# Attention pipeline on the tensor engine: where the wait on evacuated attention outputs (s_att) sits between turning the probabilities and the value matmuls

A Trainium2 kernel in raw Bass, reviewed for correctness before it was run.

## The reference

~~~python
import math
import jax, jax.numpy as jnp
from jax import lax
import numpy as np
D_MODEL = 2048
BATCH = 1
SEQ = 256
DEPTH = 1
BRANCH_W = D_MODEL // 2
N_BRANCHES = 3
CONV_A_WIDTH = 31
ATT_PATTERNS = ((128, 1), (512, 4), (2048, 16))
ATT_GROUPS = len(ATT_PATTERNS)
ATT_HEADS = 8
ATT_HEAD_DIM = BRANCH_W // ATT_HEADS
ATT_W = ATT_GROUPS * ATT_HEADS * ATT_HEAD_DIM
ATT_BLOCK = 128
CONV_C_WIDTH = 3
OFF_Q = 2 * BRANCH_W
OFF_K = OFF_Q + ATT_W
OFF_V = OFF_K + ATT_W
OFF_C = OFF_V + ATT_W
OFF_G = OFF_C + 3 * BRANCH_W
N_IN = OFF_G + N_BRANCHES * D_MODEL
MOE_EXPERTS = 64
MOE_TOPK = 8
MOE_GROUPS = 8
MOE_TOPK_GROUPS = 4
MOE_FFN = D_MODEL // 8
MOE_SHARED_FFN = MOE_FFN
MOE_ROUTED_SCALE = 2.5
MOE_BLOCK = 128
LN_EPS = 1e-5
NEG_INF = -1e30
kernel_name = "hybrid_gated_conformer_dilated_shortconv_moe"
def layer_norm(x, g, b):
    xf = x.astype(jnp.float32)
    mu = jnp.mean(xf, axis=-1, keepdims=True)
    xc = xf - mu
    var = jnp.mean(xc * xc, axis=-1, keepdims=True)
    return (xc * lax.rsqrt(var + LN_EPS) * g + b).astype(x.dtype)
def causal_depthwise_conv(x, w):
    taps = w.shape[0]
    return lax.conv_general_dilated(
        x, w[:, None, :].astype(x.dtype), window_strides=(1,), padding=[(taps - 1, 0)],
        dimension_numbers=("NWC", "WIO", "NWC"), feature_group_count=x.shape[-1])
def dilated_window_attention(q, k, v, dilation, span):
    B, S, H, dh = q.shape
    L = S // dilation
    nb = -(-L // ATT_BLOCK)
    Lp = nb * ATT_BLOCK
    def classes(t):
        t = t.reshape(B, L, dilation, H, dh).transpose(0, 2, 3, 1, 4)
        return jnp.pad(t, ((0, 0), (0, 0), (0, 0), (0, Lp - L), (0, 0)))
    def band(t):
        t = jnp.pad(t, ((0, 0), (0, 0), (0, 0), (ATT_BLOCK, 0), (0, 0)))
        t = t.reshape(B, dilation, H, nb + 1, ATT_BLOCK, dh)
        return jnp.concatenate([t[:, :, :, :-1], t[:, :, :, 1:]], axis=-2)
    qb = classes(q).reshape(B, dilation, H, nb, ATT_BLOCK, dh)
    kb = band(classes(k))
    vb = band(classes(v))
    qi = jnp.arange(ATT_BLOCK)[:, None]
    ki = jnp.arange(2 * ATT_BLOCK)[None, :]
    dist = ATT_BLOCK + qi - ki
    key_pos = (jnp.arange(nb)[:, None, None] - 1) * ATT_BLOCK + ki[None]
    valid = (dist >= 0) & (dist <= span) & (key_pos >= 0)
    s = jnp.einsum("brhnqd,brhnkd->brhnqk", qb, kb,
                   preferred_element_type=jnp.float32) * (dh ** -0.5)
    s = jnp.where(valid, s, NEG_INF)
    lse = jax.nn.logsumexp(s, axis=-1)
    p = jnp.exp(s - lse[..., None]).astype(v.dtype)
    o = jnp.einsum("brhnqk,brhnkd->brhnqd", p, vb)
    o = o.reshape(B, dilation, H, Lp, dh)[:, :, :, :L].transpose(0, 3, 1, 2, 4).reshape(B, S, H, dh)
    lse = lse.reshape(B, dilation, H, Lp)[..., :L].transpose(0, 3, 1, 2).reshape(B, S, H)
    return o, lse
def token_mixer(x, w_in, conv_a_w, conv_a_b, ln_a_g, ln_a_b, conv_c_w, w_branch, w_out):
    B, S, _ = x.shape
    u = x @ w_in
    a_in, q, k, v, c_in, g_in = jnp.split(u, [OFF_Q, OFF_K, OFF_V, OFF_C, OFF_G], axis=-1)
    a_val, a_gate = jnp.split(a_in, 2, axis=-1)
    a = a_val * jax.nn.sigmoid(a_gate)
    a = causal_depthwise_conv(a, conv_a_w) + conv_a_b
    a = jax.nn.silu(layer_norm(a, ln_a_g, ln_a_b))
    shp = (B, S, ATT_GROUPS, ATT_HEADS, ATT_HEAD_DIM)
    q, k, v = q.reshape(shp), k.reshape(shp), v.reshape(shp)
    outs, lses = [], []
    for g, (window, dilation) in enumerate(ATT_PATTERNS):
        o, lse = dilated_window_attention(q[:, :, g], k[:, :, g], v[:, :, g], dilation, window // dilation)
        outs.append(o)
        lses.append(lse)
    wgt = jax.nn.softmax(jnp.stack(lses, axis=0), axis=0).astype(x.dtype)
    att = jnp.einsum("gbsh,gbshd->bshd", wgt, jnp.stack(outs, axis=0)).reshape(B, S, BRANCH_W)
    cb, cc, ch = jnp.split(c_in, 3, axis=-1)
    c = cb * causal_depthwise_conv(cc * ch, conv_c_w)
    proj = jnp.einsum("nbsc,ncd->nbsd", jnp.stack([a, att, c], axis=0), w_branch)
    gates = jax.nn.sigmoid(g_in).reshape(B, S, N_BRANCHES, D_MODEL)
    merged = jnp.einsum("bsnd,nbsd->bsd", gates, proj)
    return merged @ w_out
def route(h, router_w, router_bias):
    T = h.shape[0]
    logits = jnp.dot(h, router_w, preferred_element_type=jnp.float32)
    scores = jax.nn.sigmoid(logits)
    choice = scores + router_bias.astype(jnp.float32)
    grp = choice.reshape(T, MOE_GROUPS, MOE_EXPERTS // MOE_GROUPS)
    grp_score = lax.top_k(grp, 2)[0].sum(-1)
    _, top_grp = lax.top_k(grp_score, MOE_TOPK_GROUPS)
    grp_mask = (top_grp[..., None] == jnp.arange(MOE_GROUPS)).any(axis=-2)
    expert_mask = jnp.repeat(grp_mask, MOE_EXPERTS // MOE_GROUPS, axis=-1)
    _, idx = lax.top_k(jnp.where(expert_mask, choice, NEG_INF), MOE_TOPK)
    w = jnp.take_along_axis(scores, idx, axis=-1)
    w = w / jnp.sum(w, axis=-1, keepdims=True) * MOE_ROUTED_SCALE
    return idx, w
def moe(h, router_w, router_bias, w_gate, w_up, w_down, ws_gate, ws_up, ws_down):
    T, D = h.shape
    idx, wts = route(h, router_w, router_bias)
    TK = T * MOE_TOPK
    flat_e = idx.reshape(-1).astype(jnp.int32)
    flat_t = jnp.broadcast_to(jnp.arange(T, dtype=jnp.int32)[:, None], (T, MOE_TOPK)).reshape(-1)
    flat_w = wts.reshape(-1)
    order = jnp.argsort(flat_e)
    e_s, t_s, w_s = flat_e[order], flat_t[order], flat_w[order]
    counts = jnp.bincount(flat_e, length=MOE_EXPERTS).astype(jnp.int32)
    padded = (counts + MOE_BLOCK - 1) // MOE_BLOCK * MOE_BLOCK
    start = jnp.cumsum(counts) - counts
    pend = jnp.cumsum(padded)
    pstart = pend - padded
    dest = pstart[e_s] + (jnp.arange(TK, dtype=jnp.int32) - start[e_s])
    n_pad = -(-TK // MOE_BLOCK) * MOE_BLOCK + MOE_EXPERTS * MOE_BLOCK
    nb = n_pad // MOE_BLOCK
    row_tok = jnp.full((n_pad,), T, jnp.int32).at[dest].set(t_s)
    row_w = jnp.zeros((n_pad,), h.dtype).at[dest].set(w_s.astype(h.dtype))
    blk_expert = jnp.clip(jnp.searchsorted(pend, jnp.arange(nb, dtype=jnp.int32) * MOE_BLOCK, side="right"),
                          0, MOE_EXPERTS - 1)
    hp = jnp.concatenate([h, jnp.zeros((1, D), h.dtype)], axis=0)
    def step(acc, blk):
        tok, w, e = blk
        xb = hp[tok]
        y = (jax.nn.silu(xb @ w_gate[e]) * (xb @ w_up[e])) @ w_down[e]
        return acc.at[tok].add(y * w[:, None]), None
    acc, _ = lax.scan(step, jnp.zeros((T + 1, D), h.dtype),
                      (row_tok.reshape(nb, MOE_BLOCK), row_w.reshape(nb, MOE_BLOCK), blk_expert))
    shared = (jax.nn.silu(h @ ws_gate) * (h @ ws_up)) @ ws_down
    return acc[:T] + shared
def setup_inputs(seed: int = 0) -> dict:
    key = jax.random.key(seed)
    ks = jax.random.split(key, 21)
    L, D, F = DEPTH, D_MODEL, MOE_FFN
    beta = (8.0 * DEPTH) ** -0.25
    def nrm(k, shape, scale):
        return jax.random.normal(k, shape, jnp.float32) * scale
    return {
        "x": nrm(ks[0], (BATCH, SEQ, D), 1.0),
        "w_in": nrm(ks[1], (L, D, N_IN), D ** -0.5),
        "conv_a_w": nrm(ks[2], (L, CONV_A_WIDTH, BRANCH_W), CONV_A_WIDTH ** -0.5),
        "conv_a_b": nrm(ks[3], (L, BRANCH_W), 0.01),
        "ln_a_g": 1.0 + nrm(ks[4], (L, BRANCH_W), 0.01),
        "ln_a_b": nrm(ks[5], (L, BRANCH_W), 0.01),
        "conv_c_w": nrm(ks[6], (L, CONV_C_WIDTH, BRANCH_W), CONV_C_WIDTH ** -0.5),
        "w_branch": nrm(ks[7], (L, N_BRANCHES, BRANCH_W, D), BRANCH_W ** -0.5),
        "w_out": nrm(ks[8], (L, D, D), D ** -0.5 * beta),
        "ln1_g": 1.0 + nrm(ks[9], (L, D), 0.01),
        "ln1_b": nrm(ks[10], (L, D), 0.01),
        "router_w": nrm(ks[11], (L, D, MOE_EXPERTS), D ** -0.5),
        "router_bias": nrm(ks[12], (L, MOE_EXPERTS), 0.01),
        "w_gate": nrm(ks[13], (L, MOE_EXPERTS, D, F), D ** -0.5),
        "w_up": nrm(ks[14], (L, MOE_EXPERTS, D, F), D ** -0.5),
        "w_down": nrm(ks[15], (L, MOE_EXPERTS, F, D), F ** -0.5 * beta),
        "ws_gate": nrm(ks[16], (L, D, MOE_SHARED_FFN), D ** -0.5),
        "ws_up": nrm(ks[17], (L, D, MOE_SHARED_FFN), D ** -0.5),
        "ws_down": nrm(ks[18], (L, MOE_SHARED_FFN, D), MOE_SHARED_FFN ** -0.5 * beta),
        "ln2_g": 1.0 + nrm(ks[19], (L, D), 0.01),
        "ln2_b": nrm(ks[20], (L, D), 0.01),
    }
def reference(x, w_in, conv_a_w, conv_a_b, ln_a_g, ln_a_b, conv_c_w, w_branch, w_out,
              ln1_g, ln1_b, router_w, router_bias, w_gate, w_up, w_down,
              ws_gate, ws_up, ws_down, ln2_g, ln2_b):
    alpha = (2.0 * DEPTH) ** 0.25
    B, S, D = x.shape
    for l in range(DEPTH):
        mix = token_mixer(x, w_in[l], conv_a_w[l], conv_a_b[l], ln_a_g[l], ln_a_b[l],
                          conv_c_w[l], w_branch[l], w_out[l])
        x = layer_norm(alpha * x + mix, ln1_g[l], ln1_b[l])
        ffn = moe(x.reshape(B * S, D), router_w[l], router_bias[l], w_gate[l], w_up[l], w_down[l],
                  ws_gate[l], ws_up[l], ws_down[l]).reshape(B, S, D)
        x = layer_norm(alpha * x + ffn, ln2_g[l], ln2_b[l])
    return x
_drawn_inputs = setup_inputs
def setup_inputs(seed=0):
    import zlib
    import numpy as np
    out = dict(_drawn_inputs(seed))
    spreads = {}
    factors = {'conv_a_b': 3.419, 'ln_a_g': 4.488, 'ln_a_b': 10.77, 'ln2_g': 33.893, 'ln2_b': 33.377}
    for name, (base, spread) in spreads.items():
        noise = np.random.default_rng([zlib.crc32(name.encode()), seed]).standard_normal(out[name].shape)
        drawn = base * np.exp(spread * noise) if base else spread * noise
        out[name] = __import__('jax').numpy.asarray(drawn.astype(out[name].dtype))
    for name, factor in factors.items():
        out[name] = (out[name] * factor).astype(out[name].dtype)
    return out
~~~

## The kernel before

This version passed the check below.

Parts that the change does not touch are left out, as marked.

~~~python
from contextlib import ExitStack
import concourse.bass as bass
from concourse import mybir
P = 128
F32 = mybir.dt.float32
F32R = mybir.dt.float32r
I32 = mybir.dt.int32
U32 = mybir.dt.uint32
ACT = mybir.ActivationFunctionType
ALU = mybir.AluOpType
AX_X = mybir.AxisListType.X
KB = 1024
N_GROUPS_ATT = 3
DILATIONS = (1, 4, 16)
SPAN = 128
N_ROUTE_GROUPS = 8
TOPK_GROUPS = 4
TOPK = 8
ROUTED_SCALE = 2.5
LN_EPS = 1e-5
NEG = -1e30
FILL = -2e38
CHOSEN = -3e38
NO_SLOT = 1000.0
SLOTS = 64
RING = 6
# ... lines 27 to 37 left out
def build(nc, x, w_in, conv_a_w, conv_a_b, ln_a_g, ln_a_b, conv_c_w, w_branch, w_out, ln1_g, ln1_b,
          router_w, router_bias, w_gate, w_up, w_down, ws_gate, ws_up, ws_down, ln2_g, ln2_b, out):
    DEPTH, D, N_IN = w_in.shape
    assert DEPTH == 1
    TOK = x.shape[1]
    TT = TOK // P
    KT = D // P
    C = conv_a_w.shape[2]
    CT = C // P
    TAPS_A = conv_a_w.shape[1]
    TAPS_C = conv_c_w.shape[1]
    HEADS = CT
    ATT_W = N_GROUPS_ATT * C
    OFF_Q = 2 * C
    OFF_C = OFF_Q + 3 * ATT_W
    OFF_G = OFF_C + 3 * C
    E = w_gate.shape[1]
    F = w_gate.shape[3]
    FT = F // P
    QUADS = E // 4
    ALPHA = float((2.0 * DEPTH) ** 0.25)
    SCALE = float(P) ** -0.5
    MASKED = NEG / SCALE
    BLOCKS = TOK // SLOTS
    MAX_JOBS = TOK * TOPK // SLOTS
    N_PAR = TAPS_A + 3 + TAPS_C
    HALF = HEADS // 2
    assert TT == 2 and KT == 16 and CT == 8 and FT == 2
    ctx = ExitStack()
    with ctx:
# ... lines 68 to 70 left out
        def sem(name):
            return ctx.enter_context(nc.semaphore(name))
# ... lines 73 to 80 left out
        dist_mod = at("dist_mod", [P, 2, 2 * P], I32, 149)
        q_k = at("q_k", [P, 2 * N_GROUPS_ATT, HALF, TOK], F32, 128)
        q_t, k_t = q_k[:, 0:N_GROUPS_ATT, :, :], q_k[:, N_GROUPS_ATT:, :, :]
        v_rows = at("v_rows", [P, N_GROUPS_ATT, HALF, TT, P], F32, 152)
        merged = at("merged", [P, KT, TOK], F32, 128)
        branch_both = at("branch_both", [P, 2, CT, TOK], F32R, 144)
# ... lines 87 to 174 left out
        ps_proj = [nc.alloc_psum_tensor(f"ps_proj{r}", [P, 512], F32) for r in range(2)]
        ps_s = [nc.alloc_psum_tensor(f"ps_s{r}", [P, 1024], F32) for r in range(2)]
        ps_t = nc.alloc_psum_tensor("ps_t", [P, 1024], F32)
# ... lines 178 to 208 left out
        s_ev = [sem(f"s_ev{r}") for r in range(2)]
        s_scored, s_masked, s_exp, s_norm, s_pturn, s_pt, s_av, s_att = map(sem, (
            "s_scored", "s_masked", "s_exp", "s_norm", "s_pturn", "s_pt", "s_av", "s_att"))
        s_asig, s_glu, s_conv, s_asum, s_acent, s_asq, s_avar, s_astd, s_anorm, s_aout = map(sem, (
            "s_asig", "s_glu", "s_conv", "s_asum", "s_acent", "s_asq", "s_avar", "s_astd", "s_anorm", "s_aout"))
# ... lines 214 to 247 left out
        BASE_OUT = at_seg["out"]["base"]
# ... lines 249 to 287 left out
        K_HALVES = (slice(0, KT // 2), slice(KT // 2, KT))
# ... lines 289 to 296 left out
        MAINS_BEFORE = {"qk0": 0, "v0": 24, "aval": 36, "qk1": 44, "v1": 68, "cc": 80}
# ... lines 298 to 334 left out
        LAST_OUT = KT // 4 - 1
        last_order = (0, 2, 1, 3)
        PAIRS = E // 2
        QUAD_SHARED = 5
# ... lines 339 to 464 left out
        def _(pool):
# ... lines 466 to 486 left out
            pool.memset(c_pad[:, :, 0:TAPS_C - 1], 0.0).then_inc(s_const, 1)
            pool.wait_ge(s_att, 4 * HALF)
            pool.memset(merged[:, :, :], 0.0).then_inc(s_pool, 1)
            pool.wait_ge(s_pool, pool_done(1))
# ... lines 491 to 519 left out
        def _(act):
# ... lines 521 to 541 left out
            def evacuate(name, i, j, u):
# ... lines 543 to 571 left out
                elif name == "gb":
# ... lines 573 to 576 left out
                    nc.scalar.activation(gated[j % 2][:, :, :], wide_out(u)[:, :, 0, :], ACT.Copy).then_inc(s_wmain, 1)
            def exps(half, head):
                for r in range(2):
                    n = 2 * (HALF * half + head) + r
                    w = N_GROUPS_ATT * P * (r + 1)
                    act.wait_ge(s_masked, n + 1)
                    nc.scalar.activation(att_p[r][:, 0:w], att_p[r][:, 0:w], ACT.Exp, bias=neg_max[r],
                                         accum_out=row_sum[r]).then_inc(s_exp, 1)
            def take_probs(half, head):
                for r in range(2):
                    n = 2 * (HALF * half + head) + r
                    act.wait_ge(s_pturn, n + 1)
                    if HALF * half + head:
                        act.wait_ge(s_av, HALF * half + head)
                    nc.scalar.activation(p_t[r][:, :, :],
                                         turned_p[r][:, 0:3 * (r + 1) * P].rearrange("p (a b) -> p a b", b=P),
                                         ACT.Copy).then_inc(s_pt, 1)
            def take_values(half, head):
                act.wait_ge(s_av, HALF * half + head + 1)
                for r in range(2):
                    nc.scalar.activation(branch[:, 1, HALF * half + head, r * P:(r + 1) * P], attended[r],
                                         ACT.Copy).then_inc(s_att, 1)
            def attend(half, w):
                if 7 <= w < 7 + HALF:
                    take_values(half, w - 7)
                if 6 <= w < 6 + HALF:
                    take_probs(half, w - 6)
                if 5 <= w < 5 + HALF:
                    exps(half, w - 5)
            def after(name, i, j):
# ... lines 607 to 749 left out
        def _(dve):
# ... lines 751 to 783 left out
            def evacuate(name, i, j, u):
# ... lines 785 to 814 left out
                elif name == "ch":
                    n = 4 * i + j
                    if j == 0 and isinstance(i, int):
                        evacuated(dve, "ch")
                        dve.wait_ge(s_pturn, 4 * HALF)
                    y = branch[:, 2, bass.ds(n, 1), :].rearrange("p a c -> p (a c)")
                    nc.vector.tensor_reduce(y, both_sums, AX_X, ALU.add).then_inc(s_ev[u.bank], 1)
# ... lines 822 to 834 left out
                elif name == "cb":
                    n = 4 * i + j
                    if j == 0 and isinstance(i, int):
                        dve.wait_ge(s_att, 4 * HALF)
                    elif not (isinstance(n, int) and n < 2):
                        dve.wait_ge(s_cbsum, n - 1)
# ... lines 841 to 873 left out
                else:
# ... lines 875 to 883 left out
                    nc.vector.tensor_tensor(g, g, gates[:, 2 * k:2 * k + 2, :], ALU.mult).then_inc(s_gated, 1)
            def softmax(half, head):
                for r in range(2):
                    n, kt = 2 * (HALF * half + head) + r, r + 1
                    if n == 0:
                        dve.wait_ge(s_const, 5)
# ... lines 890 to 898 left out
                for r in range(2):
                    n, kt = 2 * (HALF * half + head) + r, r + 1
                    dve.wait_ge(s_exp, n + 1)
                    nc.vector.reciprocal(row_rcp[r], row_sum[r]).then_inc(s_dve, 1)
# ... lines 903 to 920 left out
            def after(name, i, j):
# ... lines 922 to 930 left out
                if name in ("agate", "ch") and first and j == 0:
                    softmax(int(name == "ch"), HALF - 1)
                if name == "qk1" and (j == 3 or not first):
                    conv_tap(4 * i + j - 3, first)
# ... lines 935 to 1112 left out
                                                iota_slot[:, bass.ds(first, SLOTS)],
                                                slot_of[:, tt, bass.ds(e, 1)], None, ALU.is_equal).then_inc(s_jobsel, 1)
                    nc.vector.tensor_copy(quad_w[:, :, 0, a:a + 1], weight[:, :, bass.ds(e, 1)]).then_inc(s_jobsel, 1)
                    dve.wait_ge(s_jobsel, 8 * i + 4 * a + 3)
                    nc.vector.tensor_tensor(quad_w[:, :, 1, a:a + 1], weight[:, :, bass.ds(e, 1)],
                                            quad_w[:, :, 0, a:a + 1].bitcast(F32), ALU.subtract).then_inc(s_jobsel, 1)
            weights_of_tokens()
            select_quad(0, False)
            leave_rows(1)
            for tt in range(TT):
                dve.wait_ge(s_shsig, tt + 1)
                nc.vector.tensor_tensor(sh_hidden[tt][:, :], ps_proj[tt][:, F:2 * F], sh_hidden[tt][:, :],
                                        ALU.mult).then_inc(s_shhid, 1)
            weights_of_slots(0, swing[1])
            def add_shared():
                dve.wait_ge(s_acc, 8 * (QUAD_SHARED - 1))
                for n in range(8):
                    if n < 7:
                        dve.wait_ge(s_shd, n + 1)
                    else:
                        dve.wait_ge(s_unit, unit_number(2 * QUAD_SHARED, 0, 1))
                    cols = acc[:, n // 4, n % 4 * 512:(n % 4 + 1) * 512]
                    nc.vector.tensor_tensor(cols, shared_bank[n], cols, ALU.add).then_inc(s_shacc, 1)
                dve.wait_ge(s_shacc, 8)
            def quad(q, extra):
                dve.wait_ge(s_slotw, 4 * (q + 1))
                product(2 * q, 0)
                if is_first(q):
                    count_jobs()
                    job_tables()
                else:
                    dve.wait_ge(s_scaled, 2)
                    if not (isinstance(q, int) and q == 1):
                        dve.wait_ge(s_acc, 8 * (q - 1))
                    add_up(8 * (q - 1), 0, rows_banks)
                    add_up(8 * (q - 1), 1, rows_banks)
                if is_last(q):
                    select_job(0)
                else:
                    select_quad(q + 1, True)
                take_rows(2 * q, 0)
                product(2 * q + 1, 1)
                weights_of_slots(q + 1, swing[0])
                take_rows(2 * q + 1, 1)
            quads(dve, quad, add_shared)
            n_jobs = job_count(dve)
            dve.wait_ge(s_slotw, 4 * (QUADS + 1))
            product(PAIRS, 0)
            dve.wait_ge(s_acc, 8 * (QUADS - 1))
            for tt in range(TT):
                add_up(8 * (QUADS - 1), tt, rows_banks)
            nc.vector.memset(eps, LN_EPS).then_inc(s_eps, 1)
            for c in range(4):
                dve.wait_ge(s_yhic, c + 1)
                cols = slice(c * 512, (c + 1) * 512)
                nc.vector.tensor_tensor(y_lo[0][:, cols], y_bank[c], y_hi[0][:, cols].bitcast(F32),
                                        ALU.subtract).then_inc(s_yloc, 1)
            dve.wait_ge(s_acc, 8 * QUADS)
            for tt in range(TT):
                for c in range(4):
                    n = 4 * tt + c
                    cols = acc[:, tt, c * 512:(c + 1) * 512]
                    dve.wait_ge(s_comb, 8 * QUADS + n + 1)
                    nc.vector.tensor_tensor_reduce(cols, last_bank[n % 4], cols, 1.0, 0.0, ALU.add, ALU.add,
                                                   chunk_sum[:, tt, c:c + 1]).then_inc(s_acc, 1)
            def one_job(i):
                select_job(i)
                dve.wait_ge(s_wmm, QUADS + i + 1)
                for a in range(2):
                    rows = slice(a * SLOTS, (a + 1) * SLOTS)
                    parts = swing[0][rows, 0:8].rearrange("p (h e) -> p e h", h=2)
                    nc.vector.tensor_reduce(slot_w[rows, 0:1], parts[:, a, :], AX_X, ALU.add).then_inc(s_slotw, 1)
                dve.wait_ge(s_slotw, 4 * (QUADS + 1) + 2 * i)
                product(PAIRS + i, 0)
                for half in range(2):
                    dve.wait_ge(s_yhi, 2 * (PAIRS + i - 1) + half + 1)
                    cols = slice(half * 1024, (half + 1) * 1024)
                    nc.vector.tensor_tensor(y_lo[0][:, cols], y_half[half][:, :], y_hi[0][:, cols].bitcast(F32),
                                            ALU.subtract).then_inc(s_ylo, 1)
                dve.wait_ge(s_acc, 8 * (QUADS + i))
                for tt in range(TT):
                    add_up(8 * (QUADS + i), tt, job_banks)
                dve.wait_ge(s_acc, 8 * (QUADS + i + 1))
                dve.sem_inc(s_jobdone, 1)
            def sums_again():
                nc.vector.tensor_reduce(tiny[:, 24:32], acc[:, :, :].rearrange("p a (c k) -> p (a c) k", c=4), AX_X,
                                        ALU.add).then_inc(s_again, 1)
                dve.wait_ge(s_again, 1)
            for_more_jobs(dve, n_jobs, one_job, sums_again)
            dve.wait_ge(s_acc, 8 * (QUADS + 1))
            step(nc.vector.tensor_reduce(row_total, chunk_sum, AX_X, ALU.add))
            nc.vector.tensor_scalar(minus_mean, row_total, -1.0 / D, None, ALU.mult).then_inc(s_mean, 1)
            dve.wait_ge(s_mean, 1)
            dve.wait_ge(s_ln2p, 32)
            batch(nc.vector.scalar_tensor_tensor(out=centred[:, tt, :], in0=acc[:, tt, :], scalar=minus_mean[:, tt:tt + 1],
                                                 in1=ln2_gt[:, :], op0=ALU.add, op1=ALU.mult) for tt in range(TT))
            for tt in range(TT):
                dve.wait_ge(s_square, tt + 1)
                dve.wait_ge(s_root, tt + 1)
                step(nc.vector.reciprocal(rstd[:, tt:tt + 1], std[:, tt:tt + 1]))
                for half in range(2):
                    cols = slice(half * (D // 2), (half + 1) * (D // 2))
                    nc.vector.scalar_tensor_tensor(out=acc[:, tt, cols], in0=centred[:, tt, cols], scalar=rstd[:, tt:tt + 1],
                                                   in1=ln2_bt[:, cols], op0=ALU.mult, op1=ALU.add).then_inc(s_out[tt], 1)
        @block.tensor
        def _(pe):
            pe.wait_ge(s_const, 2)
            for n in range(8):
                tt, t = n // 4, n % 4 * 4
                if t == 0:
                    pe.wait_ge(s_x[tt], 16)
                if n >= 4:
                    pe.wait_ge(s_xlo, n - 3)
                for k in range(4):
                    ins = pe.transpose(x_ring[n % 4][:, k * P:(k + 1) * P], x_rows[:, tt, (t + k) * P:(t + k + 1) * P],
                                       ident[:, :])
                ins.then_inc(s_turned, 1)
            pe.wait_ge(s_xlo, 8)
            def first_pair(u):
                if is_first_unit(u):
                    for k, v in enumerate((u, Unit(0, 4, 0, 1))):
                        pe.wait_ge(s_lo_first, k + 1)
                        for t in range(KT // 2):
                            pe.matmul(ps_proj[v.bank][:, :], tiles(w_hi, v, False)[:, t, :], x_both[:, :, t, :],
                                      start=(t == 0), stop=False)
                            pe.matmul(ps_proj[v.bank][:, 0:TOK], tiles(w_lo, v, False)[:, t, :], x_hi[:, t, :],
                                      start=False, stop=False)
                pe.wait_ge(s_lo, u.n + 1)
                for t in range(KT // 2, KT):
                    pe.matmul(ps_proj[u.bank][:, :], tiles(w_hi, u, False)[:, t, :], x_both[:, :, t, :], start=False, stop=False)
                    ins = pe.matmul(ps_proj[u.bank][:, 0:TOK], tiles(w_lo, u, False)[:, t, :], x_hi[:, t, :],
                                    start=False, stop=(t == KT - 1))
                ins.then_inc(s_mm, 1)
            def multiply(name, i, j, u):
                if by_pair(name) and j % 2 == 0:
                    return
                if in_first_pair(u):
                    first_pair(u)
                    return
                pe.wait_ge(s_lo, u.n + 1)
                if by_pair(name):
                    for r in range(2):
                        pe.wait_ge(s_ev[r], u.bank_count - 1)
                elif name in ("aval", "cc") and i == 0 and j < 2:
                    pe.wait_ge(s_ev[u.bank], u.bank_count - 1)
                elif not u.first_bank:
                    pe.wait_ge(s_ev[u.bank], u.bank_count)
                w = wide(name, j)
                hi, lo = tiles(w_hi, u, w), tiles(w_lo, u, w)
                if w:
                    if j == 8:
                        pe.wait_ge(s_brlo, i + 1)
                    for half in range(2):
                        sums = wide_out(u)[:, half, :, :]
                        cols = slice(half * P, (half + 1) * P)
                        for t in range(CT):
                            pe.matmul(sums, hi[:, t, cols], branch_both[:, :, t, :], start=(t == 0), stop=False)
                            ins = pe.matmul(sums[:, 0, :], lo[:, t, cols], branch_hi[:, t, :], start=False,
                                            stop=(t == CT - 1))
                elif by_pair(name):
                    hi = w_hi[:, u.ring - 1:u.ring + 1, :].rearrange("p r (t c) -> p r t c", t=KT)
                    both = w_both[:, :, u.ring - 1:u.ring + 1, :].rearrange("p a r (t c) -> p a r t c", t=KT)
                    m_hi, m_lo = (merged_hi, merged_lo) if name == "out" else (x_hi, x_lo)
                    parts = ((0, KT, None),)
                    if name == "out" and j == 1 and isinstance(i, int):
                        parts = ((0, 8, 2), (8, 12, 3), (12, 16, 4))
                    for begin, end, ready in parts:
                        if ready is not None:
                            pe.wait_ge(s_mlo, ready)
                        for tt in range(TT):
                            sums = pair_out(name, j - 1 + tt)
                            for t in range(begin, end):
                                pe.matmul(sums, m_hi[:, t, tt * P:(tt + 1) * P], both[:, :, :, t, :], start=(t == 0),
                                          stop=False)
                                ins = pe.matmul(sums[:, 0:2 * P], m_lo[:, t, tt * P:(tt + 1) * P], hi[:, :, t, :],
                                                start=False, stop=(t == KT - 1))
                    ins.then_inc(s_mm, 2)
                    return
                else:
                    sums = ps_proj[u.bank]
                    for t in range(KT):
                        pe.matmul(sums[:, :], hi[:, t, :], x_both[:, :, t, :], start=(t == 0), stop=False)
                        ins = pe.matmul(sums[:, 0:TOK], lo[:, t, :], x_hi[:, t, :], start=False, stop=(t == KT - 1))
                ins.then_inc(s_mm, 1)
            def scores_of(half, head):
                for kt in (1, 2):
                    n = 2 * (HALF * half + head) + kt - 1
                    if n >= 2:
                        pe.wait_ge(s_masked, n - 1)
                    for g in range(N_GROUPS_ATT):
                        ins = pe.matmul(ps_s[kt - 1][:, g * kt * P:(g + 1) * kt * P],
                                        q_t[:, g, head, (kt - 1) * P:kt * P], k_t[:, g, head, 0:kt * P],
                                        start=True, stop=True)
                    ins.then_inc(s_scored, 1)
            def turn_probs(half, head):
                for kt in (1, 2):
                    n = 2 * (HALF * half + head) + kt - 1
                    pe.wait_ge(s_norm, n + 1)
                    if n >= 2:
                        pe.wait_ge(s_pt, n - 1)
                        pe.wait_ge(s_att, 2 * (HALF * half + head))
                    for m in range(3 * kt):
                        ins = pe.transpose(turned_p[kt - 1][:, m * P:(m + 1) * P], att_p[kt - 1][:, m * P:(m + 1) * P],
                                           ident[:, :])
                    ins.then_inc(s_pturn, 1)
            def values(half, head):
                pe.wait_ge(s_pt, 2 * (HALF * half + head) + 2)
                for kt in (1, 2):
                    for m in range(3 * kt):
                        ins = pe.matmul(attended[kt - 1], v_rows[:, m // kt, head, m % kt, :], p_t[kt - 1][:, m, :],
                                        start=(m == 0), stop=(m == 3 * kt - 1))
                ins.then_inc(s_av, 1)
            def channel_sum(src, col):
                for c in range(CT):
                    ins = pe.matmul(ps_s[0][:, col:col + TOK], ones[:, :], src[:, c, :], start=(c == 0), stop=(c == CT - 1))
                ins.then_inc(s_asum, 1)
            def turn_parameters():
                pe.wait_ge(s_par, 16 * 6)
                for r in range(2):
                    for c in range(4):
                        ins = pe.transpose(ps_s[1][:, r * 512 + c * N_PAR:r * 512 + (c + 1) * N_PAR],
                                           par_rows[:, (4 * r + c) * P:(4 * r + c + 1) * P], ident[0:N_PAR, 0:N_PAR])
                    ins.then_inc(s_turned_par, 1)
            def before_unit(name, w):
                if name == "qk0" and w == 2:
                    turn_parameters()
                if name in ("aval", "cc"):
                    half = int(name == "cc")
                    if 3 <= w < 3 + HALF:
                        if w == 3:
                            evacuated(pe, name)
                        scores_of(half, w - 3)
                    if 4 <= w < 4 + HALF:
                        turn_probs(half, w - 4)
                if name == "ch" and w == 0:
                    pe.wait_ge(s_conv, CT * TAPS_A)
                    channel_sum(branch[:, 0, :, :], 0)
                if name == "cb" and w == 0:
                    pe.wait_ge(s_asq, 1)
                    channel_sum(a_sq, 512)
            def after_unit(name, w):
                if name in ("aval", "cc") and 4 <= w < 4 + HALF:
                    values(int(name == "cc"), w - 4)
            for s in segs:
                name = s["name"]
                for i in range(s["n"] if s["unroll"] else 1):
                    for j in range(s["len"]):
                        before_unit(name, 4 * i + j)
                        multiply(name, i, j, Unit(s["base"], s["len"], i, j))
                        after_unit(name, 4 * i + j)
                if not s["unroll"]:
                    with pe.Fori(1, s["n"] - (name == "out")) as i:
                        for j in range(s["len"]):
                            multiply(name, i, j, Unit(s["base"], s["len"], i, j))
            def last_columns(j):
                r, tt = j // 2 * 2, j % 2
                pair = w_last[:, :, :, :] if r else w_both[:, :, 0:2, :]
                both = pair.rearrange("p a r (t c) -> p a r t c", t=KT)
                hi = both[:, 0, :, :, :]
                sums = pair_out("out", j)
                pe.wait_ge(s_lo, units - 2 + r)
                for b in range(2):
                    pe.wait_ge(s_ev[b], units // 2 - 3 + j // 2)
                for t in range(KT):
                    tok = slice(tt * P, (tt + 1) * P)
                    pe.matmul(sums, merged_hi[:, t, tok], both[:, :, :, t, :], start=(t == 0), stop=False)
                    ins = pe.matmul(sums[:, 0:2 * P], merged_lo[:, t, tok], hi[:, :, t, :], start=False, stop=(t == KT - 1))
                ins.then_inc(s_mm, 1)
            def turn_tokens(tt):
                pe.wait_ge(s_shifted[tt], 1)
                rows = acc[:, tt, :].rearrange("p (q t) -> p t q", t=KT)
                for n in range(4 * tt, 4 * tt + 4):
                    t = n % 4 * 4
                    for k in range(4):
                        ins = pe.transpose(tok_bank[n][:, k * P:(k + 1) * P], rows[:, t + k, :], ident[:, :])
                    ins.then_inc(s_tokturn, 1)
            def logits(tt):
                for t in range(KT):
                    if t % 4 == 0 and tt == 0:
                        pe.wait_ge(s_tokact, t // 4 + 1)
                    elif t % 4 == 0:
                        pe.wait_ge((s_tokact, s_tokdve)[t // 4 % 2], (5, 1, 6, 2)[t // 4])
                    ins = pe.matmul(swing[0][:, tt * E:(tt + 1) * E], xt[:, t, tt * P:(tt + 1) * P], rw[:, t, :],
                                    start=(t == 0), stop=(t == KT - 1))
                return ins
            def shared_in(n, tt):
                w = ring[n][:, :, :].rearrange("p a m -> p (a m)")
                for t in range(KT):
                    ins = pe.matmul(ps_proj[tt][:, n * F:(n + 1) * F], xt[:, t, tt * P:(tt + 1) * P],
                                    w[:, t * F:(t + 1) * F], start=(t == 0), stop=(t == KT - 1))
                return ins
            for j in last_order:
                last_columns(j)
            turn_tokens(0)
            pe.wait_ge(s_rw, 16)
            logits(0)
            pe.wait_ge(s_w[0], 16)
            for r in range(2):
                pe.wait_ge(s_ev[r], units // 2)
            shared_in(0, 0)
            turn_tokens(1)
            logits(1).then_inc(s_logit, 1)
            shared_in(0, 1).then_inc(s_unit, 1)
            pe.wait_ge(s_chosen, 1)
            pe.wait_ge(s_tab, 2)
            count = lambda k: swing[1][:, k * E:(k + 1) * E]
            pe.matmul(count(0), before[:, :], chosen[:, 0, :], start=True, stop=True)
            pe.matmul(count(1), ones[:, :], chosen[:, 0, :], start=True, stop=False)
            pe.matmul(count(1), before[:, :], chosen[:, 1, :], start=False, stop=True)
            pe.matmul(count(2), ones[:, :], chosen[:, 0, :], start=True, stop=False)
            pe.matmul(count(2), ones[:, :], chosen[:, 1, :], start=False, stop=True).then_inc(s_count, 1)
            pe.wait_ge(s_w[1], 16)
            shared_in(1, 0).then_inc(s_shgu, 1)
            shared_in(1, 1).then_inc(s_unit, 1)
            def gather_part(q, first, n, banks):
                for t in range(first, first + n):
                    if t >= 2:
                        pe.wait_ge(s_xt, 8 * q + t - 1)
                    for a in range(2):
                        c = (2 * t + a) * P
                        for i, (h, tt) in enumerate(((h_hi, 0), (h_hi, 1), (h_lo, 0), (h_lo, 1))):
                            ins = pe.matmul(banks[t][:, a * TOK:(a + 1) * TOK], h[:, tt, c:c + P],
                                            select[:, tt, :], start=(i == 0), stop=(i == 3))
                    ins.then_inc(s_gathered, 1)
            def slot_weights(bank):
                for k in range(2):
                    for tt in range(TT):
                        ins = pe.matmul(bank[:, 8 * k:8 * k + 8], select[:, tt, k * P:(k + 1) * P],
                                        quad_w[:, tt, :, :], start=(tt == 0), stop=(tt == TT - 1))
                ins.then_inc(s_wmm, 1)
            pe.wait_ge(s_select, 4)
            pe.wait_ge(s_hlo, 2)
            gather_part(0, 0, 4, first_banks)
            pe.wait_ge(s_shhid, 2)
            pe.wait_ge(s_xt, 3)
            for f in range(FT):
                for tt in range(TT):
                    ins = pe.transpose(swing[0][:, f * TOK + tt * P:f * TOK + (tt + 1) * P],
                                       sh_hidden[tt][:, f * P:(f + 1) * P], ident[:, :])
            ins.then_inc(s_shturn, 1)
            pe.wait_ge(s_xt, 4)
            gather_part(0, 4, 1, first_banks)
            pe.wait_ge(s_shht, 2)
            gather_part(0, 5, 3, first_banks)
            pe.wait_ge(s_xt, 7)
            slot_weights(swing[1])
            def shared_down():
                pe.wait_ge(s_w[0], 16 * unit_loads(2 * QUAD_SHARED, 0, 0))
                pe.wait_ge(s_xt, 8 * (QUAD_SHARED + 1))
                pe.wait_ge(s_hidden, 2 * QUAD_SHARED)
                for n in range(8):
                    tt, cols = n // 4, slice(n % 4 * 512, (n % 4 + 1) * 512)
                    if n == 3:
                        pe.wait_ge(s_slotw, 4 * (QUAD_SHARED + 1))
                    elif n == 4:
                        pe.wait_ge(s_yhi, 4 * QUAD_SHARED)
                        pe.wait_ge(s_ylo, 4 * QUAD_SHARED)
                    for f in range(FT):
                        ins = pe.matmul(shared_bank[n], sh_ht[f][:, tt * P:(tt + 1) * P], ring[0][:, f, cols],
                                        start=(f == 0), stop=(f == FT - 1))
                    ins.then_inc(s_shd if n < 7 else s_unit, 1)
            def gate_up(p, j, k, extra, landed, count):
                pe.wait_ge(landed, count)
                w = first_gates[j] if is_first_gate(p, j) else ring[unit_slot(j, extra)]
                for t in range(KT // 2):
                    for a in range(2):
                        ins = pe.matmul(ps_proj[k][a * SLOTS:(a + 1) * SLOTS, j // 2 * F:(j // 2 + 1) * F],
                                        xt[:, j % 2 * (KT // 2) + t, (2 * k + a) * SLOTS:(2 * k + a + 1) * SLOTS],
                                        w[:, a, t * F:(t + 1) * F], start=(j % 2 == 0 and t == 0),
                                        stop=(j % 2 == 1 and t == KT // 2 - 1))
                if not is_first_gate(p, j):
                    ins.then_inc(s_unit, 1)
            def turn_hidden(p):
                pe.wait_ge(s_hidden, p + 1)
                for f in range(FT):
                    ins = pe.transpose(swing[0][:, f * P:(f + 1) * P], hidden[:, f * P:(f + 1) * P], ident[:, :])
                ins.then_inc(s_hturned, 1)
            def turn_select(k, tt, bank):
                return pe.transpose(bank[:, k * TOK + tt * P:k * TOK + (tt + 1) * P],
                                    select[:, tt, k * P:(k + 1) * P].bitcast(F32), ident[:, :])
            def turn_selects(bank):
                for k in range(2):
                    for tt in range(TT):
                        ins = turn_select(k, tt, bank)
                ins.then_inc(s_spread, 1)
            def down(p, j, extra, landed, count, by_chunk=False, more=False):
                pe.wait_ge(landed, count)
                w = ring[unit_slot(j, extra)]
                if j == 4:
                    pe.wait_ge(s_ht, p + 1)
                    if not (isinstance(p, int) and p == 0):
                        pe.wait_ge(s_yhi, 2 * (p - more))
                        pe.wait_ge(s_ylo, 2 * (p - more))
                f = j - 4
                for c in range(4):
                    for a in range(2):
                        ins = pe.matmul(y_bank[c][a * SLOTS:(a + 1) * SLOTS, :], ht[:, f, a * SLOTS:(a + 1) * SLOTS],
                                        w[:, a, c * 512:(c + 1) * 512], start=(f == 0), stop=(f == FT - 1))
                    if by_chunk and j == 5 and c < 3:
                        ins.then_inc(s_rowchunk, 1)
                ins.then_inc(s_unit, 1)
            def combine(n, tt, pairs, banks):
                for c in range(4):
                    u = n + 4 * tt + c
                    if 4 * tt + c >= 2:
                        pe.wait_ge(s_acc, u - 1)
                    i = 0
                    for k in range(pairs):
# ... lines 1521 to 1636 left out
_INS = ['x', 'w_in', 'conv_a_w', 'conv_a_b', 'ln_a_g', 'ln_a_b', 'conv_c_w', 'w_branch', 'w_out', 'ln1_g', 'ln1_b',
        'router_w', 'router_bias', 'w_gate', 'w_up', 'w_down', 'ws_gate', 'ws_up', 'ws_down', 'ln2_g', 'ln2_b']
_OUTS = [((1, 256, 2048), 'float32')]
def kernel(**inputs):
# ... lines 1641 to 1646 left out
    for name in _INS:
        a = _np.ascontiguousarray(inputs[name])
        arrays[f"in_{name}_dram"] = a
        args.append(nc.dram_tensor(f"in_{name}_dram", a.shape, _mybir.dt.from_np(a.dtype), kind="ExternalInput").ap())
    for i, (shape, dtype) in enumerate(_OUTS):
        dt = _mybir.dt.from_np(_np.dtype(dtype))
        args.append(nc.dram_tensor(f"out_{i}_dram", shape, dt, kind="ExternalOutput").ap())
# ... lines 1654 to 1658 left out
~~~

## The change

The tensor engine used to wait for the previous head's attended values to be copied out before it turned the next head's probabilities. The transposes write `turned_p`, while only the value matmuls overwrite `attended`, so the wait moves to `values`, directly before the first write of `attended`. Transposes can then start as soon as the probabilities are normalised and `turned_p` has been copied out. This takes the scalar engine's copy of the previous head off the tensor engine's path.

~~~diff
--- before.py
+++ after.py
@@ -1309,15 +1309,16 @@
                     n = 2 * (HALF * half + head) + kt - 1
                     pe.wait_ge(s_norm, n + 1)
                     if n >= 2:
                         pe.wait_ge(s_pt, n - 1)
-                        pe.wait_ge(s_att, 2 * (HALF * half + head))
                     for m in range(3 * kt):
                         ins = pe.transpose(turned_p[kt - 1][:, m * P:(m + 1) * P], att_p[kt - 1][:, m * P:(m + 1) * P],
                                            ident[:, :])
                     ins.then_inc(s_pturn, 1)
             def values(half, head):
                 pe.wait_ge(s_pt, 2 * (HALF * half + head) + 2)
+                if HALF * half + head:
+                    pe.wait_ge(s_att, 2 * (HALF * half + head))
                 for kt in (1, 2):
                     for m in range(3 * kt):
                         ins = pe.matmul(attended[kt - 1], v_rows[:, m // kt, head, m % kt, :], p_t[kt - 1][:, m, :],
                                         start=(m == 0), stop=(m == 3 * kt - 1))
~~~

## The check

The check is the build for the chip, then a run in the instruction-level simulator with its race detector on. The run must end, and the outputs must be finite and agree with the reference within bounds. The ways it can end:

A. it passes
B. a data race: two accesses to the same memory (SBUF, PSUM or DRAM) that nothing orders, a PSUM bank conflict among them
C. a semaphore race: a wait that different increments can meet, or an increment or clear that is not ordered with a wait and can change what the wait sees
D. deadlock or hang: instructions wait on each other for ever, whether the build finds the cycle, the simulator stops, or the run times out
E. NaN or inf turns up in an output or on the way
F. wrong values: finite, but they differ from the reference by more than the check allows
G. a read of memory that was never written or still holds another tile's data, or an access out of bounds
H. the build refuses the kernel: no space, an operand or instruction that the hardware rules do not allow, or a check of the builder such as low-precision accumulation
I. the chip stops the program with an error

## The review, before the run

Let h = HALF*half + head, running 0 to 7.

**Counts and progress.** `take_values` adds 2 to `s_att` per head, 16 in all. The new wait in `values` asks for 2h, and `if HALF*half + head` skips h = 0. The scalar engine runs `take_values(h-1)` before `take_probs(h)`, for h = 1 to 3 at w = h+6. `values(h)` already waits for `s_pt` at 2h+2, so the new wait adds no cycle. The waits on 4*HALF = 16 in the pool and vector streams see the same total. No increment moves, and only the scalar engine's copies in `take_values` raise `s_att`, so the moved wait is not ambiguous.

**attended, by address.** `values(h)` overwrites what `take_values(h-1)` reads. `pe.wait_ge(s_att, 2 * (HALF * half + head))` now stands right before those matmuls. Safe.

**turned_p, by address.** `turn_probs(h)` overwrites what `take_probs(h-1)` read. `pe.wait_ge(s_pt, n - 1)` gives 2h-1 for kt=1 and 2h for kt=2, which matches. Safe.

**p_t and att_p.** `take_probs` waits for `s_av` at h before rewriting `p_t`. `turn_probs` waits for `s_norm` at n+1 before reading `att_p`. Both are unchanged.

**PSUM banks.** This is the doubtful place, because the removed wait also kept two engines off one bank. A bank holds 512 fp32 columns, and the allocations fill all eight:
- `ps_proj` has two banks, each filled by 512-column projections.
- `ps_s[0]` and `ps_s[1]` have two banks each.
- `ps_t` has two banks.

Scores take columns 0:384 of `ps_s[0]` and 0:768 of `ps_s[1]`. `turned_p[1]` is 768 contiguous columns. The scores of the next head are live at that time, so only `ps_t` can hold it, and it covers parts of both `ps_t` banks. `turned_p[0]` needs 384 columns and fits only the second bank of `ps_s[0]`.

The two 128-column `attended` tiles have no bank of their own. The natural place is the last 256 columns of `ps_t`, beside `turned_p[1]`. The spare 128 columns beside `turned_p[0]` have the same problem.

The spare columns of the score banks are unlikely. Within a half, `scores_of(h+1)` waits only on `s_masked`, so it was not ordered with `take_values(h-1)` even before the change. The definitions are not shown, so this placement is an inference. The old wait's position, ahead of the transposes instead of ahead of `values`, agrees with it.

**Trace for h = 1.**
1. `values(0,0)` finishes and raises `s_av` to 1.
2. The scalar engine runs `exps(0,1)` at w = 6. The vector engine normalises and `s_norm` reaches 3.
3. The tensor engine enters `turn_probs(0,1)` with `s_norm` ≥ 3 and `s_pt` ≥ 1 met. It transposes into `turned_p`.
4. The scalar engine reaches `take_values(0,0)` at w = 7, needs only `s_av` ≥ 1, and reads `attended`.

Steps 3 and 4 have no edge between them. `s_norm` descends from `exps(0,1)`, which precedes `take_values(0,0)` in the scalar stream and so does not cover it. `s_pt` ≥ 1 or 2 comes from `take_probs(0,0)`, earlier still. Before the change, `s_att` ≥ 2 was the missing edge. The same gap opens for every head after the first.

The Trainium skill's PSUM page says that a tensor-engine write and a scalar-engine read of one bank and quadrant collide even at disjoint columns, so guards must go by bank. A detector that knows banks should report transpose against copy.

**Other areas.** Shapes, dtypes and accumulation flags are untouched. Each `values` group starts with `start=(m == 0)` and runs with no transpose inside it, so no partial sum is disturbed. If banks were not checked, the values would be right. Nothing new is read unwritten.

**Least trust:** `turn_probs` for kt=2, writing the second `ps_t` bank while `take_values` of the previous head reads it.

A 16%, B 78%, C 1%, D 1%, E 0.5%, F 1.5%, G 0.5%, H 0.5%, I 1%.

Forecast: B

## The result

The version failed with a data race.

~~~text
PsumBankConflict: PSUM bank conflict (core 0): PE WRITE(ps_t) and the earlier Activation READ(ps_t) both use PSUM bank 7, partitions 0-31, and nothing orders them: the earlier instruction is Activation instruction #103 and engine PE is only synchronized with Activation instructions through #99. Two engines may not access one 2048-byte PSUM bank within the same 32-partition quadrant at the same time, reads included and whether or not their bytes overlap (here partitions 0-127 on Activation and 0-127 on PE): the bank is one single-ported RAM per partition and the hardware does not arbitrate. On trn2 the NEFF runs to completion and NRT reports TRAINIUM_NC_ERROR_TYPE_PSUM_COLLISION (NRT_EXEC_COMPLETED_WITH_ERR, code 1004), a colliding read can return corrupted data and a colliding Activation or DVE write is mostly dropped; measured for every pairing of a PE write, an Activation read or write and a DVE read or write in one block, clean across quadrants and across banks. Order the two with a semaphore wait, or put them on different banks. (neuron-cc's scheduler fences such pairs, in a pass concourse does not run; Tile serializes the accesses to each PSUM bank.)
Prior Instruction I-1254 : ACT Activation out=[dt.float32@branch_63_set+2176:[[6144, 128], [1, 128]]] in=[dt.float32@ps_t_set+896:[[1024, 128], [1, 128]], 0, 1, 0] func=ActivationFunctionType.Copy  update:S[s_att]++1
Current Instruction I-5977 :  PE Matmult out=[dt.float32@ps_t_set+512:[[1024, 128], [1, 128]]] in=[dt.float32@ident_78_set:[[128, 128], [1, 128]], dt.float32@att_p1_65_set+512:[[768, 128], [1, 128]]] start_tensor_calc=True stop_tensor_calc=True is_transpose=True tile_size=(128, 128) tile_position=(0, 0) 
~~~

## The repair

A later version passed the same check. Against the failing version:

~~~diff
--- before.py
+++ after.py
@@ -1305,25 +1305,25 @@
                                         start=True, stop=True)
                     ins.then_inc(s_scored, 1)
             def turn_probs(half, head):
                 for kt in (1, 2):
                     n = 2 * (HALF * half + head) + kt - 1
                     pe.wait_ge(s_norm, n + 1)
                     if n >= 2:
                         pe.wait_ge(s_pt, n - 1)
                     for m in range(3 * kt):
+                        if kt == 2 and m == 4 and HALF * half + head:
+                            pe.wait_ge(s_att, 2 * (HALF * half + head))
                         ins = pe.transpose(turned_p[kt - 1][:, m * P:(m + 1) * P], att_p[kt - 1][:, m * P:(m + 1) * P],
                                            ident[:, :])
                     ins.then_inc(s_pturn, 1)
             def values(half, head):
                 pe.wait_ge(s_pt, 2 * (HALF * half + head) + 2)
-                if HALF * half + head:
-                    pe.wait_ge(s_att, 2 * (HALF * half + head))
                 for kt in (1, 2):
                     for m in range(3 * kt):
                         ins = pe.matmul(attended[kt - 1], v_rows[:, m // kt, head, m % kt, :], p_t[kt - 1][:, m, :],
                                         start=(m == 0), stop=(m == 3 * kt - 1))
                 ins.then_inc(s_av, 1)
             def channel_sum(src, col):
                 for c in range(CT):
                     ins = pe.matmul(ps_s[0][:, col:col + TOK], ones[:, :], src[:, c, :], start=(c == 0), stop=(c == CT - 1))
                 ins.then_inc(s_asum, 1)
~~~

## Which parts matter

Each of these was run through the same check:

- only the part of the repair at lines 1314 to 1314 (from `ins = pe.transpose(turned_p[kt - 1][:, m * P:(m + 1) * P], att_p[kt - `) of the failing version: passed the check
- only the part of the repair at lines 1319 to 1320 (from `if HALF * half + head:`) of the failing version: failed with a data race, as before

## Why

**The fault.** The change deletes `pe.wait_ge(s_att, 2 * (HALF * half + head))` from `turn_probs` and puts it back in `values`, which runs after `turn_probs`. In its new place it still protects the bytes of `attended`. It no longer protects the PSUM bank those bytes share with part of `turned_p[1]`.

**Reading the message.**
- The prior instruction is an Activation Copy that raises `s_att`, so it belongs to `take_values`. Its output is at element 2176 of `branch`, whose row is 6144 = 3 * 8 * 256 elements. Index 1 of the first free dimension starts at 8 * 256 = 2048, and 2176 - 2048 = 128 is head 0, r = 1. This is the second copy of `take_values(0, 0)`, and it reads `ps_t` columns 896 to 1023.
- The current instruction is a transpose that reads `att_p1` at column 512 and writes `ps_t` at column 512. With P = 128 that is m = 4 of the kt = 2 pass, and `turned_p[1]` starts at `ps_t` column 0.
- A bank holds 512 fp32 columns, so columns 512 and 896 are both in the second bank of `ps_t`, which the message calls bank 7. The bytes are disjoint; the bank is the same.

**Which head.** The copy follows `values(0, 0)` through `s_av`, and `turn_probs(0, 0)` comes before `values(0, 0)` on the tensor engine. `values(0, 1)` waits for `s_att` at 2, which covers the copy for everything later. The transpose is therefore in `turn_probs(0, 1)`, with n = 3.

**Why nothing orders them.**
1. In the scalar stream, `attend` at w = 6 issues `take_probs(0, 0)` and then `exps(0, 1)`. At w = 7 it issues `take_values(0, 0)`.
2. At n = 3 the tensor engine waits for `s_norm` at 4 and `s_pt` at 2. These reach back to `exps(0, 1)` and `take_probs(0, 0)`, both ahead of the copy in the scalar stream.
3. The tensor engine can then write bank 7 while the copy is still pending. The message agrees: PE is synchronized only through Activation #99, and the copy is #103. Before the change, `s_att` at 2 supplied the edge.

**The repair.** The added lines in `turn_probs` do the work: `if kt == 2 and m == 4 and HALF * half + head:` with the wait on `s_att` at 2h, where h = HALF * half + head. Transposes m = 0 to 3 write `ps_t` columns 0 to 511, the other bank. Only m = 4 and 5 write columns 512 to 767. The wait stands before the first write to the shared bank and asks for both copies of the previous head. This is a real ordering edge and does more than quiet the check. It adds no cycle: the version before the change waited for the same count earlier in `turn_probs` and passed.

Deleting the two lines in `values` has no part in the cure. The run with only the added wait passed, and the run with only the deletion failed as before. Once the wait is in `turn_probs`, the one in `values` is redundant, because `turn_probs` of the same head runs first on the same engine with the same threshold.

**Not settled.** The definitions of `attended` and `turned_p` are left out. The message places `attended[1]` and `turned_p[1]`, but not `attended[0]` or `turned_p[0]`. Which scalar instruction #99 is cannot be counted from the shown lines. The time gained by either version was not run.

## On a chip

Yes, if the two overlap in time: the Trainium skill's PSUM page says that a tensor-engine write and a scalar-engine read of one bank and quadrant raise PSUM_COLLISION (status 1004) even at disjoint columns, and that the reader mostly gets wrong data, which here would be the attended values copied into `branch`. The tool's message agrees on the collision and the status, and says that a colliding read can return corrupted data. Whether the timing on a chip makes them overlap was not run.

## The review in hindsight

The forecast was right, and so was the cause. Two steps decided it. The first was counting columns against banks with the layout left out, which led to "The natural place is the last 256 columns of `ps_t`, beside `turned_p[1]`"; the message confirms this for `attended[1]`, at column 896. The second was the trace for h = 1, which showed that `s_norm` and `s_pt` lead back only to scalar work ahead of `take_values(0,0)`. The place named as least trusted, kt = 2 writing the second `ps_t` bank, is the reported one.

One claim goes further than its support: "The same gap opens for every head after the first." Only h = 1 was traced. At h = 4 the `s_norm` wait leads back to `exps(1, 0)`, in the other half. If the scalar stream issues `take_values(0, 3)` before that, an edge already exists there. The calls to `attend` are left out, so the claim needed its own trace or a qualifier. It does not change the outcome.

## What to carry to other kernels

When a semaphore wait is moved later on the grounds that the bytes it guards are written later, list every PSUM access, reads included, that it used to stand in front of and place each by bank and quadrant as well as by column. A wait that looks too early for the addresses may be the only thing keeping two engines off one bank. When a tile spans two banks, check which of its writes fall in the shared bank and whether a wait stands before the first of them; here a wait before m = 4 of the kt = 2 pass was enough for the check.
